# A change to a kernel

A Trainium2 kernel in raw Bass. Each change is traced through the code before it is run; then its result is given, and at the end why.

## The inputs

From the reference program:

~~~python
D_MODEL = 2048
BATCH = 1
SEQ = 512
DEPTH = 1
GRID_W = 64
CTX_LEN = 256
MIX_WIDTH = D_MODEL
HG_WIDTH = MIX_WIDTH // 2
DA_WIDTH = MIX_WIDTH - HG_WIDTH
HG_EXPAND = 128
HG_HEADS = HG_WIDTH // HG_EXPAND
HG_CHUNK = 64
DA_HEAD_DIM = 64
DA_V_DIM = 2 * DA_HEAD_DIM
DA_HEADS = DA_WIDTH // DA_V_DIM
Q_BLOCK = 128
ROPE_BASE = 10000.0
PEER_HEADS = 8
PEER_NKEYS = 128
PEER_EXPERTS = PEER_NKEYS * PEER_NKEYS
PEER_QDIM = 256
PEER_TOPK = 16
PEER_BLOCK = 128
RMS_EPS = 1e-6
IN_WIDTHS = (HG_WIDTH,) * 5 + (DA_WIDTH,) * 3
IN_COLS = sum(IN_WIDTHS)
IN_SPLITS = tuple(int(s) for s in np.cumsum(IN_WIDTHS)[:-1])
kernel_name = 'hybrid_hgrn2_diffattn_peer_block'
F32 = jnp.float32
_drawn_inputs = setup_inputs
def setup_inputs(seed: int = 0) -> dict:
    key = jax.random.key(seed)
    ks = jax.random.split(key, 22)
    L = DEPTH
    def nrm(k, shape, s):
        return jax.random.normal(k, shape, jnp.float32) * s
    return {
        'x': nrm(ks[0], (BATCH, SEQ, D_MODEL), 1.0),
        'c': nrm(ks[1], (BATCH, D_MODEL), 1.0),
        'ctx': nrm(ks[2], (BATCH, CTX_LEN, D_MODEL), 1.0),
        'c_ctx': nrm(ks[3], (D_MODEL,), 1.0),
        'w_ada': nrm(ks[4], (L, D_MODEL, 6 * D_MODEL), 0.5 * D_MODEL ** -0.5),
        'b_ada': nrm(ks[5], (L, 6 * D_MODEL), 0.01),
        'norm1_g': 1.0 + nrm(ks[6], (L, D_MODEL), 0.1),
        'w_in': nrm(ks[7], (L, D_MODEL, IN_COLS), D_MODEL ** -0.5),
        'hg_gamma': nrm(ks[8], (L + 1, 2, HG_WIDTH), 0.5),
        'hg_norm_g': 1.0 + nrm(ks[9], (L, HG_WIDTH), 0.1),
        'da_lambda_q1': nrm(ks[10], (L, DA_HEAD_DIM), 0.1),
        'da_lambda_k1': nrm(ks[11], (L, DA_HEAD_DIM), 0.1),
        'da_lambda_q2': nrm(ks[12], (L, DA_HEAD_DIM), 0.1),
        'da_lambda_k2': nrm(ks[13], (L, DA_HEAD_DIM), 0.1),
        'da_subln_g': 1.0 + nrm(ks[14], (L, DA_WIDTH), 0.1),
        'w_out': nrm(ks[15], (L, MIX_WIDTH, D_MODEL), MIX_WIDTH ** -0.5),
        'norm2_g': 1.0 + nrm(ks[16], (L, D_MODEL), 0.1),
        'peer_w_query': nrm(ks[17], (L, D_MODEL, PEER_HEADS * PEER_QDIM), D_MODEL ** -0.5),
        'peer_sub_keys': nrm(ks[18], (L, PEER_HEADS, 2, PEER_NKEYS, PEER_QDIM // 2), (PEER_QDIM // 2) ** -0.5),
        'peer_u': nrm(ks[19], (L, PEER_EXPERTS, D_MODEL), D_MODEL ** -0.5),
        'peer_v': nrm(ks[20], (L, PEER_EXPERTS, D_MODEL), 0.5),
        'final_norm_g': 1.0 + nrm(ks[21], (D_MODEL,), 0.1),
    }
def setup_inputs(seed=0):
    import zlib
    import numpy as np
    out = dict(_drawn_inputs(seed))
    spreads = {}
    factors = {'b_ada': 3.645,
     'hg_gamma': 6.391,
     'hg_norm_g': 3.222,
     'da_lambda_q1': 8.0,
     'da_lambda_q2': 3.856,
     'da_subln_g': 2.776}
    for name, (base, spread) in spreads.items():
        noise = np.random.default_rng([zlib.crc32(name.encode()), seed]).standard_normal(out[name].shape)
        drawn = base * np.exp(spread * noise) if base else spread * noise
        out[name] = __import__('jax').numpy.asarray(drawn.astype(out[name].dtype))
    for name, factor in factors.items():
        out[name] = (out[name] * factor).astype(out[name].dtype)
    return out
~~~

## The kernel

This version passes the check below. Parts that the changes do not touch are left out, as marked.

~~~python
import math
from contextlib import ExitStack
import numpy as np
import concourse.bass as bass
from concourse import mybir
F32 = mybir.dt.float32
F32R = mybir.dt.float32r
U8 = mybir.dt.uint8
U32 = mybir.dt.uint32
ALU = mybir.AluOpType
ACT = mybir.ActivationFunctionType
AX = mybir.AxisListType
P = 128
D = 2048
KT = D // P
SEQ = 512
CTX = 256
TOK = CTX + SEQ
HEADS = 8
# ... lines 20 to 33 left out
TOPK = 16
NKEYS = 128
E_TILES = NKEYS
PAIR = 2
def adaln_and_norm(nc, k, dram):
    with ExitStack() as ctx:
        sb = lambda n, s, d=F32: ctx.enter_context(nc.sbuf_tensor(n, s, d))
        pb = lambda n: ctx.enter_context(nc.psum_tensor(n, [P, 512], F32))
        sem = lambda n: k.semaphore(nc, n)
# ... lines 43 to 62 left out
        block = ctx.enter_context(nc.Block())
        chunks = ADA1 * P // 512
        @block.sync
        def _(sp):
            sp.dma_start(craw[:], dram["c"]).then_inc(s_small, 16)
            sp.dma_start(b_ada[:], dram["b_ada"][:, 0:ADA1]).then_inc(s_small, 16)
            sp.dma_start(g1[:], dram["norm1_g"]).then_inc(s_small, 16)
            sp.dma_start(k.ident[:], dram["ident"]).then_inc(s_small, 16)
            sp.dma_start(x[:, :, 0:CTX], dram["ctx"]).then_inc(s_c, 16)
            sp.dma_start(x[:, :, CTX:TOK], dram["x"]).then_inc(s_x, 16)
            with sp.Fori(0, chunks) as i:
                for s in range(4):
                    sp.wait_ge(s_adad, 4 * i + s + 1)
                    sp.dma_start(stage[s][:], dram["w_ada"][bass.ds(i, 1), :, s * UNIT:(s + 1) * UNIT].rearrange("a p n -> (a p) n")).then_inc(s_ada[s], 16)
        @block.gpsimd
        def _(pool):
            nc.gpsimd.memset(k.ones[:], 1.0).then_inc(s_ones, 1)
            nc.gpsimd.memset(k.eps[:], EPS).then_inc(s_ones, 1)
        @block.scalar
        def _(act):
            act.wait_ge(s_small, 64)
            nc.scalar.activation(csig[:], craw[:], ACT.Sigmoid).then_inc(s_sig, 1)
            act.wait_ge(s_c, 16)
            act.wait_ge(s_x, 16)
            for t in range(KT):
                if t >= 2:
                    act.wait_ge(s_sqd, t - 1)
                nc.scalar.activation(xsq[:, t % 2, :], x[:, t, :], ACT.Square).then_inc(s_sq, 1)
            act.wait_ge(s_ones, 2)
            act.wait_ge(s_sqd, KT)
            nc.scalar.activation(rstd[:, 0:CTX], ss_ctx[:, 0:CTX], ACT.Ln, bias=k.eps[:], scale=1.0 / D).then_inc(s_ln, 1)
            nc.scalar.activation(rstd[:, CTX:TOK], ss_lat[:], ACT.Ln, bias=k.eps[:], scale=1.0 / D).then_inc(s_ln, 1)
            act.wait_ge(s_ln, 2)
            nc.scalar.activation(rstd[:], rstd[:], ACT.Exp, scale=-0.5).then_inc(s_rstd, 1)
            act.wait_ge(s_gain, 1)
            for t in range(KT):
                act.wait_ge(s_xn, t + 1)
                for j, (a, b) in enumerate(((CTX, TOK), (0, CTX))):
                    nc.scalar.activation(x[:, t, a:b], x[:, t, a:b], ACT.Identity, bias=mod[:, t, j:j + 1],
                                         scale=gain[:, t, j:j + 1]).then_inc(s_h, 1)
        @block.vector
        def _(dve):
            dve.sem_inc(s_row, 2)
            dve.wait_ge(s_sig, 1)
            nc.vector.tensor_tensor(k.c_act[:], craw[:], csig[:], ALU.mult).then_inc(s_cact, 1)
            dve.wait_ge(s_rstd, 1)
            for c in range(chunks):
                for t in range(c * KT // chunks, (c + 1) * KT // chunks):
                    nc.vector.tensor_tensor(x[:, t, :], x[:, t, :], rstd[:], ALU.mult).then_inc(s_xn, 1)
# ... lines 112 to 122 left out
            for t in range(KT):
# ... lines 124 to 126 left out
                nc.vector.tensor_tensor(k.h_lo[:, t, :], x[:, t, :], k.h_hi[:, t, :].bitcast(F32), ALU.subtract).then_inc(s_lo, 1)
        @block.tensor
        def _(pe):
            pe.sem_inc(s_adad, 4)
            pe.wait_ge(s_ones, 2)
            for t in range(KT):
                pe.wait_ge(s_sq, t + 1)
                nc.tensor.matmul(ss_ctx[:, 0:CTX], k.ones[:], xsq[:, t % 2, 0:CTX], start=t == 0, stop=t == KT - 1)
                nc.tensor.matmul(ss_lat[:], k.ones[:], xsq[:, t % 2, CTX:TOK], start=t == 0, stop=t == KT - 1).then_inc(s_sqd, 1)
            pe.wait_ge(s_cact, 1)
            with pe.Fori(0, chunks // 2) as i:
                for c in range(2):
                    pe.wait_ge(s_row, 2 * i + c + 1)
                    for s in range(4):
                        pe.wait_ge(s_ada[s], 32 * i + 16 * c + 16)
                        for t in range(4):
                            last = nc.tensor.matmul(p_row[c][0:2, :], k.c_act[:, 4 * s + t, :], stage[s][:, t * 512:(t + 1) * 512],
                                                    start=s + t == 0, stop=s + t == 6)
                        last.then_inc(s_adad, 1)
            pe.wait_ge(s_row, chunks + 2)
            for t in range(ADA1):
                last = nc.tensor.matmul(p_col[:, 2 * t:2 * t + 2], row[:, t * P:(t + 1) * P], k.ident[0:2, 0:2],
                                        start=True, stop=True)
            last.then_inc(s_col, 1)
def input_projection(nc, k, dram):
    with ExitStack() as ctx:
        sb = lambda n, s, d=F32: ctx.enter_context(nc.sbuf_tensor(n, s, d))
        pb = lambda n: ctx.enter_context(nc.psum_tensor(n, [P, 512], F32))
        sem = lambda n: k.semaphore(nc, n)
# ... lines 156 to 163 left out
        s_w = [sem(f"p1_w_in{s}") for s in range(2)]
        s_a = [sem(f"p1_ada_in{s}") for s in range(2)]
        s_b = sem("p1_bias_in")
        s_hi, s_lo, s_mm, s_acc, s_modp, s_mod = (sem("p1_w_hi"), sem("p1_w_lo"), sem("p1_units_multiplied"),
                                                  sem("p1_ada_steps"), sem("p1_ada_columns"), sem("p1_mod"))
        s_lat, s_ctx = sem("p1_lat_banks_full"), sem("p1_ctx_banks_full")
        s_evl, s_evc = sem("p1_lat_banks_read"), sem("p1_ctx_banks_read")
        s_st = [sem("p1_lat_stored"), sem("p1_ctx_stored")]
        block = ctx.enter_context(nc.Block())
# ... lines 173 to 180 left out
        def _(sp):
            sp.dma_start(b_ada[:], dram["b_ada"][:, ADA1:ADA]).then_inc(s_b, 16)
            with sp.Fori(0, groups) as g:
                for u in range(4):
                    sp.wait_ge(s_lo, 4 * g + u + 1)
                    sp.dma_start(stage[u % 2][:], dram["w_in"][bass.ds(g, 1), :, u * UNIT:(u + 1) * UNIT].rearrange("a p n -> (a p) n")).then_inc(s_w[u % 2], 16)
                    sp.wait_ge(s_acc, 16 * g + 4 * u + 4)
                    sp.dma_start(ada[u % 2][:], dram["w_ada"][bass.ds(g + ADA1 // 4, 1), :, u * UNIT:(u + 1) * UNIT].rearrange("a p n -> (a p) n")).then_inc(s_a[u % 2], 16)
        @block.scalar
        def _(act):
# ... lines 191 to 196 left out
            for a, b, context in loops:
                with act.Fori(a // 2, b // 2) as gg:
                    for q in range(2):
                        g = 2 * gg + q
                        for c in range(4):
# ... lines 202 to 205 left out
                            act.dma_start(dram["proj_lat"][bass.ds(4 * g + c, 1)].rearrange("a p n -> (a p) n"), out[:, c, :]).then_inc(s_st[0], 16)
# ... lines 207 to 214 left out
                        nc.scalar.activation(k.mod2[:, bass.ds(4 * g, 4)], p_mod[:, 0:4], ACT.Copy).then_inc(s_mod, 1)
# ... lines 216 to 218 left out
        def _(dve):
            dve.sem_inc(s_lo, 2)
            dve.sem_inc(s_acc, 8)
            for a, b, context in loops:
                with dve.Fori(a // 2, b // 2) as gg:
                    for q in range(2):
                        for u in range(4):
# ... lines 226 to 230 left out
                            nc.vector.tensor_tensor(w_lo[s][:], stage[s][:], w_hi[s][:].bitcast(F32), ALU.subtract).then_inc(s_lo, 1)
                            dve.wait_ge(s_a[s], 64 * gg + (32 * q + 16 * (u // 2) + 16))
                            for t in range(4):
# ... lines 234 to 236 left out
                                if u + t == 0:
                                    dve.wait_ge(s_modp, 2 * gg + (q + 1))
                                    nc.vector.tensor_scalar(acc[q][:], w, c, None, ALU.mult).then_inc(s_acc, 1)
                                else:
                                    nc.vector.scalar_tensor_tensor(acc[q][:], w, c, acc[q][:], ALU.mult, ALU.add).then_inc(s_acc, 1)
# ... lines 242 to 245 left out
        def _(pe):
# ... lines 247 to 278 left out
def mixers(nc, k, dram):
    with ExitStack() as ctx:
        sb = lambda n, s, d=F32: ctx.enter_context(nc.sbuf_tensor(n, s, d))
        pb = lambda n, w: ctx.enter_context(nc.psum_tensor(n, [P, w], F32))
        sem = lambda n: k.semaphore(nc, n)
# ... lines 284 to 318 left out
        z = {n: sem("p2_" + n) for n in names.split()}
        s_in = [sem(f"p2_in{s}") for s in range(2)]
        block = ctx.enter_context(nc.Block())
# ... lines 322 to 343 left out
        def _(sp):
            for dst, name in ((perm, "rope_perm"), (cos, "rope_cos"), (sin, "rope_sin"),
                              (gamma, "hg_gamma"), (hgn, "hg_norm_g"), (dan, "da_subln_g")):
                sp.dma_start(dst[:], dram[name]).then_inc(z["const_in"], 16)
            sp.dma_start(mask_in, dram["level_masks"]).then_inc(z["const_in"], 16)
            sp.dma_start(lamv[:], dram["da_lambda"].to_broadcast([P, 4, 64])).then_inc(z["const_in"], 16)
            pl = dram["proj_lat"].rearrange("(a h) p n -> h p a n", a=8)
            pc = dram["proj_ctx"]
            for hh, h, par in heads(sp):
                W(sp, "done", 1, h, 1)
                sp.dma_start(lat[par][:], pl[bass.ds(h, 1)].rearrange("o p a n -> (o p) a n")).then_inc(s_in[par], 16)
                for a in range(5):
                    sp.dma_start(cx[par][:, a], pc[a, :, :, bass.ds(P * h, P)].rearrange("c p n -> p c n")).then_inc(s_in[par], 16)
        IN = 96
        @block.gpsimd
        def _(pool):
            pool.wait_ge(z["const_in"], 128)
            for hh, h, par in heads(pool):
                W(pool, "done", 1, h, 2)
                pool.wait_ge(s_in[par], IN * hh + IN)
                nc.gpsimd.tensor_tensor(kt[:, CTX:TOK], lat[par][:, DA_K], cos[:], ALU.mult).then_inc(z["cos"], 1)
                nc.gpsimd.tensor_tensor(qt[:], lat[par][:, DA_Q], cos[:], ALU.mult).then_inc(z["cos"], 1)
                W(pool, "cum", 2, h, 2)
                for l in range(LEVELS):
                    L = P >> (l + 1)
                    nb_ = P // (2 * L)
                    if l >= 2:
                        W(pool, "lv", 8, h, l)
                    o = lev[l % 2]
                    ref = [cumv(c, L, L, 1).to_broadcast([P, LT, nb_, L]) for c in range(2)]
                    nc.gpsimd.tensor_tensor(halfv(o[:, 0], L, 0), ref[0], cumv(0, L, 1, L), ALU.subtract)
                    nc.gpsimd.tensor_tensor(halfv(o[:, 0], L, 1), cumv(1, L, L, L), ref[1], ALU.subtract)
                    nc.gpsimd.tensor_tensor(halfv(o[:, 1], L, 0), ref[1], cumv(1, L, 0, L), ALU.subtract)
                    nc.gpsimd.tensor_tensor(halfv(o[:, 1], L, 1), cumv(0, L, L + 1, L), ref[0], ALU.subtract).then_inc(z["x"], 1)
                    if l == 1:
                        nc.gpsimd.tensor_tensor(kd[0][:], cum[0][:, :, P:P + 1].to_broadcast([P, NT, P]), cum[0][:, :, 1:P + 1], ALU.subtract).then_inc(z["kda"], 1)
                        nc.gpsimd.tensor_tensor(qi[1][:], cum[1][:, CT:NT, P:P + 1].to_broadcast([P, LT, P]), cum[1][:, CT:NT, 0:P], ALU.subtract).then_inc(z["qia"], 1)
        @block.scalar
        def _(act):
# ... lines 383 to 386 left out
            for hh, h, par in heads(act):
# ... lines 388 to 447 left out
                nc.scalar.activation(rd[:], A[:, 0:SEQ], ACT.Ln, bias=k.eps[:], scale=1.0 / P).then_inc(z["dln"], 1)
# ... lines 449 to 457 left out
        def _(dve):
# ... lines 459 to 464 left out
            v.tensor_tensor(gdiff[:], gamma[:, 0], gamma[:, 1], ALU.subtract).then_inc(z["lam_steps"], 1)
            v.tensor_tensor(lamp[:], lamv[:, 0:2], lamv[:, 2:4], ALU.mult).then_inc(z["ready"], 1)
            dve.wait_ge(z["lam_steps"], 2)
            v.tensor_scalar(omlb[:], lb[:], -1.0, 1.0, ALU.mult, ALU.add).then_inc(z["lam_steps"], 1)
# ... lines 469 to 471 left out
            v.tensor_tensor(neglam[:], lame[:, 1:2], lame[:, 0:1], ALU.subtract).then_inc(z["lam_steps"], 1)
            dve.wait_ge(z["lam_steps"], 6)
            v.tensor_scalar(neglam[:], neglam[:], -LAM_INIT, None, ALU.add).then_inc(z["lam_steps"], 1)
            v.tensor_scalar(dan[:], dan[:], 1.0 - LAM_INIT, None, ALU.mult).then_inc(z["lam_steps"], 1)
            dve.wait_ge(z["lam_steps"], 8)
            for hh, h, par in heads(dve):
# ... lines 478 to 480 left out
                v.tensor_tensor(q[:], lat[par][:, HG_Q], sq[:], ALU.mult).then_inc(z["q"], 1)
                W(dve, "sig", 6, h, 6)
                for d in range(2):
                    col = bass.ds(h, 1)
                    v.tensor_scalar(f[d][:], f[d][:], omlb[:, d, col], lb[:, d, col], ALU.mult, ALU.add).then_inc(z["f_steps"], 1)
                    W(dve, "f_steps", 2, h, d + 1)
                    v.tensor_scalar(key[d][:], f[d][:], -1.0, 1.0, ALU.mult, ALU.add).then_inc(z["key"], 1)
# ... lines 488 to 490 left out
                for j, bank in enumerate((E, F)):
                    v.tensor_tensor(ropet[:, j], bank[:], sin[:], ALU.mult).then_inc(z["rope_tmp"], 1)
# ... lines 493 to 502 left out
                def maxima(b):
# ... lines 504 to 508 left out
                    v.tensor_scalar(nb[:, 2 * b:2 * b + 2], nmx[:, 2 * b:2 * b + 2], 0.125, None, ALU.mult).then_inc(z["nb"], 1)
                def probs(b):
# ... lines 511 to 513 left out
                    v.tensor_tensor(rlam[:, b:b + 1], rinv[:, 2 * b + 1:2 * b + 2], neglam[:], ALU.mult).then_inc(z["inv"], 1)
                    W(dve, "inv", 8, h, 2 * b + 2)
                    v.tensor_scalar(ex[1][b % 2][:], ex[1][b % 2][:], rlam[:, b:b + 1], None, ALU.mult).then_inc(z["p_scaled"], 1)
                    W(dve, "p_scaled", 4, h, b + 1)
                    v.scalar_tensor_tensor(ex[0][b % 2][:], ex[0][b % 2][:], rinv[:, 2 * b:2 * b + 1], ex[1][b % 2][:], ALU.mult, ALU.add).then_inc(z["p"], 1)
                def operands(l):
# ... lines 520 to 524 left out
                    v.tensor_tensor(o[:, 1], o[:, 1], q[:], ALU.mult).then_inc(z["ab"], 1)
# ... lines 526 to 550 left out
                for d in range(2):
                    v.tensor_tensor(kd[d][:], kd[d][:], key[d][:].rearrange("p (t n) -> p t n", t=NT), ALU.mult).then_inc(z["kd"], 1)
# ... lines 553 to 564 left out
                v.scalar_tensor_tensor(gate[:], lat[par][:, HG_G], hgn[:, bass.ds(h, 1)], sg[:], ALU.mult, ALU.mult).then_inc(z["gate"], 1)
# ... lines 566 to 569 left out
                for j in range(5):
                    for d, u, t in ((0, uf[j], j), (1, ub[j], (1, 0, 5, 4, 3)[j])):
                        if j == 0:
                            last = v.tensor_copy(st[d][:, 0], u)
                        else:
                            last = v.scalar_tensor_tensor(st[d][:, j], st[d][:, j - 1], dc[d][:, t:t + 1], u, ALU.mult, ALU.add)
# ... lines 576 to 579 left out
                v.scalar_tensor_tensor(k.mix[:, bass.ds(h + HEADS, 1)].rearrange("p a n -> p (a n)"), E[:], dan[:, bass.ds(h, 1)], rd[:], ALU.mult, ALU.mult).then_inc(z["hmul"], 1)
                W(dve, "hrs", 1, h, 1)
                v.tensor_tensor(hgo[:], F[:], rh[:], ALU.mult).then_inc(z["hmul"], 1)
                W(dve, "hmul", 2, h, 2)
                W(dve, "gate", 1, h, 1)
                v.tensor_tensor(k.mix[:, bass.ds(h, 1)].rearrange("p a n -> p (a n)"), hgo[:], gate[:], ALU.mult).then_inc(z["done"], 1)
        @block.tensor
        def _(pe):
            mm, tr = nc.tensor.matmul, nc.tensor.transpose
            pe.wait_ge(z["const_in"], 128)
            for hh, h, par in heads(pe):
# ... lines 591 to 596 left out
                mm(E[:], perm[:], lat[par][:, DA_K], start=True, stop=True).then_inc(z["rot"], 1)
                mm(F[:], perm[:], lat[par][:, DA_Q], start=True, stop=True).then_inc(z["rot"], 1)
# ... lines 599 to 603 left out
                def scores(b):
                    if b >= 1:
                        W(pe, "e", 8, h, 2 * b)
                    for c, bank in enumerate((A, B)):
                        lanes = slice(64 * c, 64 * c + 64)
                        for lo, hi in ((0, 512), (512, TOK)):
                            last = mm(bank[:, lo:hi], qt[lanes, b * P:(b + 1) * P], kt[lanes, lo:hi], start=True, stop=True)
# ... lines 611 to 620 left out
                def attend(b):
                    W(pe, "tp_read", 4, h, b + 1)
                    for t in range(NT):
                        vt = cx[par][:, 4, t] if t < CT else iv[:, 1, t - CT]
                        last = mm(E[:, b * P:(b + 1) * P], vt, pt[b % 2][:, t * P:(t + 1) * P], start=t == 0, stop=t == NT - 1)
                    last.then_inc(z["pv"], 1)
                def level(l):
# ... lines 628 to 633 left out
                    for t in range(LT):
                        w = slice(t * P, (t + 1) * P)
                        a, b_ = (diag[:, w], q[:, w]) if l == 0 else (lev[(l - 1) % 2][:, 0, w], lev[(l - 1) % 2][:, 1, w])
                        last = mm(F[:, w], a, b_, start=True, stop=True)
# ... lines 638 to 670 left out
                mm(A[:, 0:SEQ], k.ones[:], sqd[:], start=True, stop=True).then_inc(z["dss"], 1)
                level(7)
                W(pe, "tkd_read", 2, h, 2)
                for j in range(5):
                    for d, t in ((0, j), (1, (1, 0, 5, 4, 3)[j])):
                        vt = cx[par][:, 2, t] if t < CT else iv[:, 0, t - CT]
                        out = B[:, d * 512 + j * P:d * 512 + (j + 1) * P] if j < 4 else A[:, 512 + d * P:512 + (d + 1) * P]
                        last = mm(out, kdt[d][:, t], vt, start=True, stop=True)
# ... lines 679 to 682 left out
                for t in range(LT):
                    w = slice(t * P, (t + 1) * P)
                    mm(F[:, w], iv[:, 0, t], sc[:, w], start=True, stop=False)
                    mm(F[:, w], st[0][:, t + 1], qi[0][:, t], start=False, stop=False)
                    last = mm(F[:, w], st[1][:, LT - t], qi[1][:, t], start=False, stop=True)
# ... lines 688 to 690 left out
                mm(E[:], k.ones[:], sqh[:], start=True, stop=True).then_inc(z["hss"], 1)
def output_and_query(nc, k, dram):
    with ExitStack() as ctx:
        sb = lambda n, s, d=F32: ctx.enter_context(nc.sbuf_tensor(n, s, d))
        pb = lambda n: ctx.enter_context(nc.psum_tensor(n, [P, 512], F32))
        sem = lambda n: k.semaphore(nc, n)
# ... lines 697 to 700 left out
        tmp = sb("x_delta", [P, 2, SEQ])
        xsq = sb("x1_sq", [P, 2, SEQ])
        rstd = sb("rstd2", [P, SEQ])
        p_out, p_ss = [pb(f"wo_out{s}") for s in range(4)], pb("ss2")
        names = "in mix_hi mix_lo hi lo mm ev x1 sq sqd ln rstd gain xn h h_hi h_lo qev"
        z = {n: sem("p3_" + n) for n in names.split()}
        s_w = [sem(f"p3_w_in{s}") for s in range(2)]
        block = ctx.enter_context(nc.Block())
# ... lines 709 to 711 left out
        def _(sp):
            sp.dma_start(k.x[:], dram["x"]).then_inc(z["in"], 16)
            sp.dma_start(g2n[:], dram["norm2_g"]).then_inc(z["in"], 16)
            for w_name, first in (("w_out", 0), ("w_query", G)):
                with sp.Fori(0, G) as g:
                    for u in range(4):
                        sp.wait_ge(z["lo"], 8 * g + (8 * first + 2 * u + 1))
                        sp.dma_start(stage[u % 2][:], dram[w_name][bass.ds(g, 1), :, u * UNIT:(u + 1) * UNIT].rearrange("a p n -> (a p) n")).then_inc(s_w[u % 2], 16)
        @block.gpsimd
        def _(pool):
            pool.wait_ge(z["in"], 32)
            with pool.Fori(0, G) as g:
                for c in range(4):
                    tile = bass.ds(4 * g + c, 1)
                    pool.wait_ge(z["ev"], 4 * g + c + 5)
                    nc.gpsimd.tensor_tensor(k.x[:, tile].rearrange("p a n -> p (a n)"), k.x[:, tile].rearrange("p a n -> p (a n)"),
                                            tmp[:, c % 2], ALU.add).then_inc(z["x1"], 1)
        @block.scalar
        def _(act):
            act.sem_inc(z["ev"], 4)
            act.wait_ge(z["in"], 32)
            with act.Fori(0, G) as g:
                for c in range(4):
                    act.wait_ge(z["mm"], 32 * g + (28 + c + 1 + 8))
                    act.wait_ge(z["x1"], 4 * g + c + 1)
                    nc.scalar.activation(tmp[:, c % 2], p_out[c][:], ACT.Copy, scale=k.mod2[:, bass.ds(4 * g + c, 1)]).then_inc(z["ev"], 1)
                for c in range(4):
                    act.wait_ge(z["x1"], 4 * g + c + 3)
                    act.wait_ge(z["sqd"], 4 * g + c + 1)
                    nc.scalar.activation(xsq[:, c % 2], k.x[:, bass.ds(4 * g + c, 1)].rearrange("p a n -> p (a n)"), ACT.Square).then_inc(z["sq"], 1)
# ... lines 742 to 749 left out
            with act.Fori(G, 2 * G) as g:
                for c in range(4):
                    act.wait_ge(z["mm"], 32 * g + (28 + c + 1 + 8))
                    act.wait_ge(z["h_lo"], KT)
                    nc.scalar.activation(k.q[:, bass.ds(4 * g + (c - 4 * G), 1)].rearrange("p a n -> p (a n)"), p_out[c][:], ACT.Copy).then_inc(z["ev"], 1)
        @block.vector
        def _(dve):
            v = nc.vector
            dve.sem_inc(z["lo"], 3)
            def split(g, u, j, first):
                n = 8 * first + 2 * u + j
                dve.wait_ge(s_w[u % 2], 32 * g + (32 * first + 16 * (u // 2) + 16))
                dve.wait_ge(z["mm"], 32 * g + (4 * n + 4))
# ... lines 763 to 765 left out
                v.tensor_tensor(w_lo[j][:], stage[u % 2][:, w], w_hi[j][:].bitcast(F32), ALU.subtract).then_inc(z["lo"], 1)
            for t in range(KT):
                v.tensor_copy(k.a_hi[:, t], k.mix[:, t]).then_inc(z["mix_hi"], 1)
                dve.wait_ge(z["mix_hi"], t + 1)
                v.tensor_tensor(k.a_lo[:, t], k.mix[:, t], k.a_hi[:, t].bitcast(F32), ALU.subtract).then_inc(z["mix_lo"], 1)
# ... lines 771 to 776 left out
            with dve.Fori(1, G) as g:
# ... lines 778 to 783 left out
            v.scalar_tensor_tensor(gain[:], k.mod2[:, 2 * KT:3 * KT], 1.0, g2n[:], ALU.add, ALU.mult).then_inc(z["gain"], 1)
            dve.wait_ge(z["rstd"], 1)
            for t in range(KT):
                v.tensor_tensor(k.q[:, t], k.x[:, t], rstd[:], ALU.mult).then_inc(z["xn"], 1)
                if t >= 1:
# ... lines 789 to 791 left out
                    v.tensor_tensor(k.a_lo[:, t - 1], k.q[:, t - 1], k.a_hi[:, t - 1].bitcast(F32), ALU.subtract).then_inc(z["h_lo"], 1)
# ... lines 793 to 795 left out
            v.tensor_tensor(k.a_lo[:, KT - 1], k.q[:, KT - 1], k.a_hi[:, KT - 1].bitcast(F32), ALU.subtract).then_inc(z["h_lo"], 1)
# ... lines 797 to 799 left out
            with dve.Fori(1, G) as g:
# ... lines 801 to 804 left out
        def _(pe):
            pe.sem_inc(z["mm"], 8)
            pe.sem_inc(z["sqd"], 2)
            pe.sem_inc(z["x1"], 2)
            def group(g, first, ready):
                for u in range(4):
                    for j in range(2):
# ... lines 812 to 814 left out
                        for c in range(4):
                            if u + j == 0:
                                pe.wait_ge(z["ev"], 4 * g + (4 * first + c + 1))
# ... lines 818 to 822 left out
                            last.then_inc(z["mm"], 1)
# ... lines 824 to 830 left out
            with pe.Fori(2, G) as g:
# ... lines 832 to 835 left out
            with pe.Fori(1, G) as g:
                group(g, G, None)
def retrieval(nc, k, dram):
    with ExitStack() as ctx:
        sb = lambda n, s, d=F32: ctx.enter_context(nc.sbuf_tensor(n, s, d))
        sem = lambda n: k.semaphore(nc, n)
        HJ = 2 * HEADS
        keys = sb("sub_keys", [P, HJ, NKEYS])
        s_sb = [sb(f"key_scores{s}", [P, HJ, NKEYS]) for s in range(2)]
# ... lines 845 to 849 left out
        hot = [sb(f"pick{j}", [P, HEADS * TOPK, TOPK]) for j in range(2)]
        res = sb("picked", [P, 3, HEADS * TOPK])
        gsum, ginv = sb("softmax_sum", [P, HEADS]), sb("softmax_inv", [P, HEADS])
        ps = [ctx.enter_context(nc.psum_tensor(f"p_scores{s}", [P, HJ * NKEYS // 2], F32)) for s in range(2)]
        pt = ctx.enter_context(nc.psum_tensor("p_picked", [P, 512], F32))
        names = ("turn in s ev m1 i1 r1 m2 i2 sif cand cm1 ci1 cr1 cm2 ci2 ab abf eq pick red gd ge gs gi g tr tread")
        z = {n: sem("p4_" + n) for n in names.split()}
        block = ctx.enter_context(nc.Block())
        LOW = -3.0e38
        @block.sync
        def _(sp):
            sp.dma_start(keys[:], dram["sub_keys"]).then_inc(z["in"], 16)
            sp.dma_start(iota16[:], dram["iota"][:, 0:TOPK]).then_inc(z["in"], 16)
        @block.tensor
        def _(pe):
            pe.wait_ge(z["in"], 32)
            def scores(t):
                for j in range(HJ):
                    half, col = j // HEADS, j % HEADS
                    if col == 0 and t > 0:
                        pe.wait_ge(z["ev"], 2 * t - 1 + half)
                    last = nc.tensor.matmul(ps[half][:, col * NKEYS:(col + 1) * NKEYS], k.q[:, j, t * P:(t + 1) * P],
                                            keys[:, j], start=True, stop=True)
                    if col == HEADS - 1:
                        last.then_inc(z["s"], 1)
            pe.sem_inc(z["tr"], 1)
            scores(0)
            for t in range(LT):
                if t + 1 < LT:
                    scores(t + 1)
                pe.wait_ge(z["red"], 2 * t + 2)
                pe.wait_ge(z["g"], t + 1)
                if t > 0:
                    pe.wait_ge(z["tread"], t)
                for j in range(3):
                    last = nc.tensor.transpose(pt[:, j * P:(j + 1) * P], res[:, j], k.ident[:])
                last.then_inc(z["tr"], 1)
        @block.scalar
        def _(act):
            def evacuate(t, s, first):
                if not first:
                    act.wait_ge(z["i2"], t - 1)
                for half in range(2):
                    act.wait_ge(z["s"], 2 * t + (half + 1))
                    nc.scalar.activation(s_sb[s][:, half * HEADS:(half + 1) * HEADS], ps[half][:].rearrange("p (a n) -> p a n", n=NKEYS),
                                         ACT.Copy).then_inc(z["ev"], 1)
            def finish(t):
                act.wait_ge(z["gd"], t + 1)
                nc.scalar.activation(res[:, 2], res[:, 2], ACT.Exp).then_inc(z["ge"], 1)
                act.wait_ge(z["tr"], t + 2)
                nc.scalar.activation(k.picked[:, :, bass.ds(t * P, P)], pt[:, 0:3 * P].rearrange("p (j n) -> p j n", j=3), ACT.Copy).then_inc(z["tread"], 1)
            evacuate(0, 0, True)
            evacuate(1, 1, True)
            finish(0)
            evacuate(2, 0, False)
            finish(1)
            evacuate(3, 1, False)
            finish(2)
            finish(3)
        @block.vector
        def _(dve):
# ... lines 911 to 938 left out
            with dve.Fori(0, LT // 2) as tt:
                for s in range(2):
                    t = 2 * tt + s
                    dve.wait_ge(z["ev"], 2 * t + 2)
# ... lines 943 to 945 left out
                    pair = sv[:].rearrange("p (h j) a -> p h j a", j=2)
                    shape = [P, HEADS, TOPK, TOPK]
                    v.tensor_tensor(cand[:].rearrange("p h (a b) -> p h a b", a=TOPK),
                                    pair[:, :, 0, :].rearrange("p h (a o) -> p h a o", o=1).to_broadcast(shape),
                                    pair[:, :, 1, :].rearrange("p h (o b) -> p h o b", o=1).to_broadcast(shape), ALU.add).then_inc(z["cand"], 1)
                    dve.wait_ge(z["cand"], t + 1)
                    dve.sem_inc(z["turn"], 1)
                    top16(t, "c", HEADS, lambda h: cand[:, h], lambda h: best[:, h], lambda h: ci[:, h])
                    flat = ci[:].rearrange("p h n -> p (h n)")
                    v.tensor_single_scalar(cab[:, 0], flat, 4, ALU.logical_shift_right)
                    v.tensor_single_scalar(cab[:, 1], flat, 15, ALU.bitwise_and).then_inc(z["ab"], 1)
                    dve.wait_ge(z["tr"], t + 1)
                    v.tensor_tensor(res[:, 2].rearrange("p (h n) -> p h n", n=TOPK), best[:], best[:, :, 0:1].to_broadcast([P, HEADS, TOPK]),
                                    ALU.subtract).then_inc(z["gd"], 1)
                    dve.wait_ge(z["ab"], t + 1)
                    v.tensor_copy(cabf[:], cab[:]).then_inc(z["abf"], 1)
                    dve.wait_ge(z["abf"], t + 1)
                    shape = [P, HEADS * TOPK, TOPK]
                    for j in range(2):
                        v.tensor_tensor(hot[j][:], cabf[:, j].rearrange("p (n o) -> p n o", o=1).to_broadcast(shape),
                                        iota16[:].rearrange("p (o a) -> p o a", o=1).to_broadcast(shape), ALU.is_equal).then_inc(z["eq"], 1)
                    for j in range(2):
                        dve.wait_ge(z["eq"], 2 * t + (j + 1))
                        by_head = hot[j][:].rearrange("p (h n) a -> p h n a", n=TOPK)
                        index = sif[:].rearrange("p (h j) (o a) -> p h j o a", j=2, o=1)[:, :, j]
                        v.tensor_tensor(by_head, by_head, index.to_broadcast([P, HEADS, TOPK, TOPK]), ALU.mult).then_inc(z["pick"], 1)
                    for j in range(2):
                        dve.wait_ge(z["pick"], 2 * t + (j + 1))
                        v.tensor_reduce(res[:, j], hot[j][:], AX.X, ALU.add).then_inc(z["red"], 1)
                    dve.wait_ge(z["ge"], t + 1)
                    w = res[:, 2].rearrange("p (h n) -> p h n", n=TOPK)
                    v.tensor_reduce(gsum[:], w, AX.X, ALU.add).then_inc(z["gs"], 1)
                    dve.wait_ge(z["gs"], t + 1)
                    v.reciprocal(ginv[:], gsum[:]).then_inc(z["gi"], 1)
                    dve.wait_ge(z["gi"], t + 1)
                    v.tensor_tensor(w, w, ginv[:].rearrange("p (h o) -> p h o", o=1).to_broadcast([P, HEADS, TOPK]), ALU.mult).then_inc(z["g"], 1)
def gate_matrix(nc, k, dram):
    with ExitStack() as ctx:
        sb = lambda n, s, d=F32: ctx.enter_context(nc.sbuf_tensor(n, s, d))
        sem = lambda n: k.semaphore(nc, n)
# ... lines 986 to 996 stand in the diff
        @block.sync
        def _(sp):
            sp.dma_start(iota[:], dram["iota"]).then_inc(z["in"], 16)
            with sp.Fori(0, SEQ // TB // 2) as b:
                for s in range(2):
                    sp.wait_ge(z["ev"], 2 * QB * b + (QB * (s + 1) + 4))
                    sp.dma_start(dram["gate"][:, :, bass.ds(2 * TB * b + TB * s, TB)].rearrange("a p n -> p a n"), gs[s][:]).then_inc(s_st[s], 16)
            for s in range(2):
                sp.wait_ge(s_st[s], 16 * (SEQ // TB // 2 + 1))
        @block.vector
        def _(dve):
            dve.wait_ge(z["in"], 16)
            with dve.Fori(0, SEQ // 16) as i:
                for s in range(4):
# ... lines 1011 to 1028 stand in the diff
            act.sem_inc(z["ev"], 4)
            act.sem_inc(s_st[0], 16)
            act.sem_inc(s_st[1], 16)
            with act.Fori(0, SEQ // TB // 2) as b:
                for r in range(2):
                    act.wait_ge(s_st[r], 16 * b + 16)
                    with act.Fori(0, QB // 4) as i:
                        for s in range(4):
                            act.wait_ge(z["mm"], 2 * QB * b + (QB * r + s + 5) + 4 * i)
                            out = gs[r][:, :, bass.ds(16 * i + 4 * s, QUAD)].rearrange("p a n -> p n a")
                            nc.scalar.activation(out, pg[s][:].rearrange("p (n a) -> p n a", n=QUAD), ACT.Copy).then_inc(z["ev"], 1)
def experts(nc, k, dram):
    with ExitStack() as ctx:
        sb = lambda n, s, d=F32: ctx.enter_context(nc.sbuf_tensor(n, s, d))
        pb = lambda n: ctx.enter_context(nc.psum_tensor(n, [P, 512], F32))
        sem = lambda n: k.semaphore(nc, n)
        HT = TILE // 2
        free = k.q[:].rearrange("p k n -> p (k n)")
        u_st = [free[:, s * HT:(s + 1) * HT] for s in range(2)]
        v_st = [free[:, s * HT:(s + 1) * HT] for s in range(2, 4)]
        u_hi, u_lo = [sb(f"u_hi{s}", [P, HT], F32R) for s in range(4)], [sb(f"u_lo{s}", [P, HT], F32R) for s in range(4)]
        v_hi, v_lo = [sb(f"v_hi{s}", [P, HT], F32R) for s in range(4)], [sb(f"v_lo{s}", [P, HT], F32R) for s in range(4)]
        gt = [free[:, 4 * HT + s * SEQ:4 * HT + (s + 1) * SEQ] for s in range(2)]
        af = [free[:, 4 * HT + s * SEQ:4 * HT + (s + 1) * SEQ] for s in range(2, 4)]
        a_hi, a_lo = [sb(f"act_hi{s}", [P, SEQ], F32R) for s in range(2)], [sb(f"act_lo{s}", [P, SEQ], F32R) for s in range(2)]
        pu, pv = [pb(f"p_u{s}") for s in range(2)], [pb(f"p_v{s}") for s in range(4)]
        names = "u_hi u_lo v_hi v_lo umm vmm act ga ahi alo ev"
        z = {n: sem("p6_" + n) for n in names.split()}
        s_u, s_v, s_g = ([sem(f"p6_{n}_in{s}") for s in range(2)] for n in "uvg")
        block = ctx.enter_context(nc.Block())
        N = E_TILES // PAIR
        def pairs(eng):
            with eng.Fori(0, N - 1) as i:
                yield i, False
            yield N - 1, True
        u_src = lambda i, j: dram["u"][bass.ds(2 * i + j // 2, 1), :, (j % 2) * HT:(j % 2 + 1) * HT].rearrange("a p n -> (a p) n")
        v_src = lambda i, j: dram["v"][bass.ds(2 * i + j % 2, 1), :, (j // 2) * HT:(j // 2 + 1) * HT].rearrange("a p n -> (a p) n")
        @block.sync
        def _(sp):
            def load_u(i, j, first=False):
                if not (first and j < 2):
                    sp.wait_ge(z["u_lo"], 4 * i + (j - 1))
                sp.dma_start(u_st[j % 2], u_src(i, j)).then_inc(s_u[j % 2], 16)
            for j in range(4):
                load_u(0, j, True)
            for i, last_pair in pairs(sp):
                for j in range(4):
                    sp.wait_ge(z["v_lo"], 4 * i + (j + 1))
                    sp.dma_start(v_st[j % 2], v_src(i, j)).then_inc(s_v[j % 2], 16)
                    if j < 2:
                        sp.wait_ge(z["ga"], 2 * i + (j + 1))
                        sp.dma_start(gt[j], dram["gate"][bass.ds(2 * i + j, 1)].rearrange("a p n -> (a p) n")).then_inc(s_g[j], 16)
                if not last_pair:
                    for j in range(4):
                        load_u(i + 1, j)
        @block.scalar
        def _(act):
# ... lines 1086 to 1110 left out
        def _(dve):
# ... lines 1112 to 1115 left out
            dve.sem_inc(z["ev"], 4)
            def u_low(i, j):
                dve.wait_ge(z["u_hi"], 4 * i + (j + 1))
                v.tensor_tensor(u_lo[j][:], u_st[j % 2], u_hi[j][:].bitcast(F32), ALU.subtract).then_inc(z["u_lo"], 1)
            def v_low(i, j):
                dve.wait_ge(z["v_hi"], 4 * i + (j + 1))
                v.tensor_tensor(v_lo[j][:], v_st[j % 2], v_hi[j][:].bitcast(F32), ALU.subtract).then_inc(z["v_lo"], 1)
            def weigh(i, a):
# ... lines 1124 to 1126 left out
                v.tensor_tensor(af[a], af[a], gt[a], ALU.mult).then_inc(z["ga"], 1)
# ... lines 1128 to 1130 left out
                v.tensor_tensor(a_lo[a][:], af[a], a_hi[a][:].bitcast(F32), ALU.subtract).then_inc(z["alo"], 1)
            for j in range(4):
                u_low(0, j)
            for i, last_pair in pairs(dve):
# ... lines 1135 to 1140 left out
                for m in range(KT):
                    dve.wait_ge(z["vmm"], 16 * i + (m + 17))
                    v.scalar_tensor_tensor(k.x[:, m], pv[m % 4][:], k.mod2[:, 3 * KT + m:3 * KT + m + 1], k.x[:, m], ALU.mult, ALU.add).then_inc(z["ev"], 1)
# ... lines 1144 to 1146 left out
        def _(pe):
            pe.sem_inc(z["umm"], 4)
            pe.sem_inc(z["vmm"], 16)
            with pe.Fori(0, N) as i:
# ... lines 1151 to 1161 left out
                for m0 in range(0, KT, 4):
                    for a in range(PAIR):
                        for m in range(m0, m0 + 4):
# ... lines 1165 to 1170 left out
                            if a == 0:
                                pe.wait_ge(z["ev"], 16 * i + (m + 1))
# ... lines 1173 to 1177 left out
def final_norm(nc, k, dram):
    with ExitStack() as ctx:
        sb = lambda n, s, d=F32: ctx.enter_context(nc.sbuf_tensor(n, s, d))
        sem = lambda n: k.semaphore(nc, n)
        fg, rstd, xsq = sb("final_g", [P, KT]), sb("rstd3", [P, SEQ]), sb("x2_sq", [P, KT, SEQ])
        ss = ctx.enter_context(nc.psum_tensor("ss3", [P, SEQ], F32))
        z = {n: sem("p7_" + n) for n in ("in", "sq", "ss", "ln", "rstd", "y", "st")}
        block = ctx.enter_context(nc.Block())
        @block.sync
        def _(sp):
            sp.dma_start(fg[:], dram["final_norm_g"]).then_inc(z["in"], 16)
            for q in range(4):
                sp.wait_ge(z["y"], 4 * q + 4)
                sp.dma_start(dram["out"][:, 4 * q:4 * q + 4], xsq[:, 4 * q:4 * q + 4]).then_inc(z["st"], 16)
            sp.wait_ge(z["st"], 64)
        @block.scalar
        def _(act):
            for t in range(KT):
                nc.scalar.activation(xsq[:, t], k.x[:, t], ACT.Square).then_inc(z["sq"], 1)
            act.wait_ge(z["ss"], 1)
            nc.scalar.activation(rstd[:], ss[:], ACT.Ln, bias=k.eps[:], scale=1.0 / D).then_inc(z["ln"], 1)
            act.wait_ge(z["ln"], 1)
            nc.scalar.activation(rstd[:], rstd[:], ACT.Exp, scale=-0.5).then_inc(z["rstd"], 1)
        @block.tensor
        def _(pe):
            for t in range(KT):
                pe.wait_ge(z["sq"], t + 1)
                last = nc.tensor.matmul(ss[:], k.ones[:], xsq[:, t], start=t == 0, stop=t == KT - 1)
            last.then_inc(z["ss"], 1)
        @block.vector
        def _(dve):
            dve.wait_ge(z["in"], 16)
            dve.wait_ge(z["rstd"], 1)
            for t in range(KT):
                nc.vector.scalar_tensor_tensor(xsq[:, t], k.x[:, t], fg[:, t:t + 1], rstd[:], ALU.mult, ALU.mult).then_inc(z["y"], 1)
class Shared:
    def __init__(self):
        self.semaphores = []
    def semaphore(self, nc, name):
# ... lines 1217 to 1223 left out
def program(nc, dram, upto=99):
    with ExitStack() as ctx:
# ... lines 1226 to 1237 left out
        k.mix = k.q = sb("mix_then_query", [P, KT, SEQ])
# ... lines 1239 to 1242 left out
        k.x, k.a_hi, k.a_lo = sb("x", [P, KT, SEQ]), sb("h2_hi", [P, KT, SEQ], F32R), sb("h2_lo", [P, KT, SEQ], F32R)
# ... lines 1244 to 1246 left out
        with ExitStack() as c1:
            k.picked = c1.enter_context(nc.sbuf_tensor("picked_t", [P, 3, SEQ], F32))
            retrieval(nc, k, dram)
            if upto == 4:
                return dump(nc, k.picked, dram["out"][:, 0:3])
# ... lines 1252 to 1256 left out
def dump(nc, src, dst):
    with nc.semaphore("dump") as s, nc.Block() as block:
        @block.sync
        def _(sp):
            sp.dma_start(dst, src[:]).then_inc(s, 16)
            sp.wait_ge(s, 16)
# ... lines 1263 to 1275 left out
def rope_tables():
    tok, feat = np.arange(SEQ), np.arange(P)
    n_freq = 16
    inv = 10000.0 ** (-np.arange(n_freq, dtype=np.float32) / n_freq)
    pos = np.where((feat % 64 < 32)[:, None], (tok // 64)[None, :], (tok % 64)[None, :]).astype(np.float32)
# ... lines 1281 to 1291 left out
def layout(inputs):
# ... lines 1293 to 1312 left out
    a["sub_keys"] = np.ascontiguousarray(np.asarray(inputs["peer_sub_keys"][0]).reshape(2 * HEADS, NKEYS, P).transpose(2, 0, 1))
    a["iota"] = np.tile(np.arange(NKEYS, dtype=np.float32), (P, 1))
# ... lines 1315 to 1318 left out
def kernel(**inputs):
# ... lines 1320 to 1324 left out
    dram["out"] = nc.dram_tensor("y_features", (P, KT, SEQ), F32, kind="ExternalOutput").ap()
    for name, shape in (("proj_lat", (IN_TILES, P, SEQ)), ("proj_ctx", (5, CT, P, HEADS * P)), ("gate", (NKEYS, NKEYS, SEQ))):
# ... lines 1327 to 1330 left out
    return np.ascontiguousarray(y.transpose(2, 1, 0)).reshape(1, SEQ, D)
~~~

## The check

Each version is built for the chip and then run in the instruction-level simulator with its race detector on. The run must end, and the outputs must be finite and agree with the reference within bounds. A version can fail by a data race, a semaphore race, a deadlock, NaN or inf, wrong values, a read of memory that it has not written, or a refusal by the build. The simulator fills memory that was never written with NaN and refuses most reads of bytes that still belong to an earlier tile.

## Change 1, to the kernel above

~~~diff
--- before.py
+++ after.py
@@ -986,11 +986,11 @@
         QUAD = 4
         iota = sb("iota128", [P, NKEYS])
         hots = k.q[:].rearrange("p k n -> p (k n)")[:, 0:8 * QUAD * NKEYS].rearrange("p (s n a) -> p s n a", n=QUAD, a=NKEYS)
-        hot1, hot2 = ([hots[:, 4 * j + s] for s in range(4)] for j in range(2))
+        hot1, hot2 = hots[:, 0:4], hots[:, 4:8]
         TB = 64
         gs = [sb(f"gate_block{s}", [P, NKEYS, TB]) for s in range(2)]
         pg = [ctx.enter_context(nc.psum_tensor(f"p_gate{s}", [P, 512], F32)) for s in range(4)]
-        z = {n: sem("p5_" + n) for n in ("in", "hot", "mm", "ev")}
+        z = {n: sem("p5_" + n) for n in ("in", "hot1", "diff2", "hot2", "mm", "ev")}
         s_st = [sem(f"p5_stored{s}") for s in range(2)]
         block = ctx.enter_context(nc.Block())
         QB = TB // QUAD
@@ -1011,18 +1011,30 @@
                     dve.wait_ge(z["mm"], 4 * i + s + 1)
                     for n in range(QUAD):
                         tok = bass.ds(16 * i + (4 * s + n), 1)
-                        nc.vector.tensor_scalar(hot2[s][:, n], iota[:], k.picked[:, 1, tok], None, ALU.is_equal)
-                        last = nc.vector.tensor_scalar(hot1[s][:, n], iota[:], k.picked[:, 0, tok], k.picked[:, 2, tok], ALU.is_equal, ALU.mult)
-                    last.then_inc(z["hot"], 1)
+                        last = nc.vector.tensor_scalar(hot1[:, s, n], iota[:], k.picked[:, 0, tok], k.picked[:, 2, tok], ALU.is_equal, ALU.mult)
+                    last.then_inc(z["hot1"], 1)
+                    dve.wait_ge(z["diff2"], 4 * i + s + 1)
+                    nc.vector.tensor_scalar(hot2[:, s], hot2[:, s], 0.0, None, ALU.is_equal).then_inc(z["hot2"], 1)
+        @block.gpsimd
+        def _(pool):
+            pool.wait_ge(z["in"], 16)
+            with pool.Fori(0, SEQ // 16) as i:
+                for s in range(4):
+                    pool.wait_ge(z["mm"], 4 * i + s + 1)
+                    second = k.picked[:, 1, bass.ds(16 * i + 4 * s, QUAD)].rearrange("p (n o) -> p n o", o=1)
+                    nc.gpsimd.tensor_tensor(hot2[:, s], second.to_broadcast([P, QUAD, NKEYS]),
+                                            iota[:].rearrange("p (o a) -> p o a", o=1).to_broadcast([P, QUAD, NKEYS]),
+                                            ALU.subtract).then_inc(z["diff2"], 1)
         @block.tensor
         def _(pe):
             pe.sem_inc(z["mm"], 4)
             with pe.Fori(0, SEQ // 16) as i:
                 for s in range(4):
-                    pe.wait_ge(z["hot"], 4 * i + s + 1)
+                    pe.wait_ge(z["hot1"], 4 * i + s + 1)
+                    pe.wait_ge(z["hot2"], 4 * i + s + 1)
                     pe.wait_ge(z["ev"], 4 * i + s + 1)
                     for n in range(QUAD):
-                        last = nc.tensor.matmul(pg[s][:, n * NKEYS:(n + 1) * NKEYS], hot2[s][:, n], hot1[s][:, n], start=True, stop=True)
+                        last = nc.tensor.matmul(pg[s][:, n * NKEYS:(n + 1) * NKEYS], hot2[:, s, n], hot1[:, s, n], start=True, stop=True)
                     last.then_inc(z["mm"], 1)
         @block.scalar
         def _(act):
~~~

### Trace

1. The diff, hunk by hunk.
   - Hunk 1a: `hot1, hot2` turn from lists of four views into slices `hots[:, 0:4]` and `hots[:, 4:8]` of the overlay on `k.q`.
   - Hunk 1b: semaphore `hot` is replaced by `hot1`, `diff2` and `hot2`.
   - Hunk 2a, vector: only the four `hot1[:, s, n]` operations remain, then a wait on `diff2` and one in-place `tensor_scalar` on `hot2[:, s]`.
   - Hunk 2b, a new gpsimd body: it waits on `in` and `mm`, reads `k.picked[:, 1, ...]` and `iota`, writes `hot2[:, s]` and increments `diff2`.
   - Hunk 2c, tensor: it waits on `hot1`, `hot2` and `ev`, and indexes the matmul operands as `hot2[:, s, n]` and `hot1[:, s, n]`.

2. Views. `k.q` is `[P, KT, SEQ]`, 8192 floats a partition. `hots` takes 8·4·128 = 4096 of them, shaped `[P, 8, 4, 128]`. Before, `hot1[s]` was `hots[:, s]` and `hot2[s]` was `hots[:, 4 + s]`. Now `hot1[:, s, n]` is row s and `hot2[:, s]` is row 4+s. For s=3, n=3, `hot1` covers floats 1920 to 2047, and `hot2[:, 3]` covers 3584 to 4095. These are the same bytes as before. The two halves are disjoint, and no space is added.

3. Names. Does anything still use `z["hot"]`? The whole phase is printed. Sync uses `in` and `ev`, scalar uses `mm` and `ev`, and tensor uses the new names. None asks for `hot`. The semaphore count of this phase rises from 6 to 8. Retrieval takes 30 or so through the same `k.semaphore`. The body of that helper is left out, so whether the total across phases is near the limit cannot be formed; two more is a small growth.

4. Gpsimd operands. Shapes: `k.picked[:, 1, bass.ds(16 * i + 4 * s, QUAD)]` is `[P, 4]`, rearranged to `[P, 4, 1]` and broadcast to `[P, 4, 128]`. `iota` is `[P, 128]`, made `[P, 1, 128]` and broadcast to the same shape. The output `hot2[:, s]` is `[P, 4, 128]`. All three match, and all are F32 in SBUF: `k.picked` is an `sbuf_tensor` and `hots` lies on `sb("mix_then_query", ...)`. The Trainium skill's GPSIMD engine reference bars that engine from PSUM only, and no operand is there. Partitions come from dim 0 with no later partition step. A dynamic slice as a gpsimd operand already stands in `output_and_query`, where `k.x[:, tile]` is built from the loop register. Broadcast inputs with a zero step already stand in the mixers' `ref`. Largest token index: i=31, s=3 gives 508..511, inside SEQ.

5. Values. The old line compared `iota` with `k.picked[:, 1, tok]` for tok = 16i+4s+n. The new subtraction gives `picked[tok] - iota[a]` at (n, a) with the same tok. For equal finite floats it is exactly 0.0; for unequal ones it is nonzero, since both are small index values and any difference is far above the subnormal range. Then `tensor_scalar(hot2[:, s], hot2[:, s], 0.0, None, ALU.is_equal)` makes 1 or 0. The result equals the old one-hot row. `hot1` keeps its weight multiply by `k.picked[:, 2, tok]`, and the matmul keeps `hot2` stationary and `hot1` moving, so key 2 is still on output partitions.

6. Who writes `iota` and `k.picked` before Pool reads them? `iota` comes by DMA with `then_inc(z["in"], 16)`, and Pool waits for 16, which is the full count. `k.picked` was written by scalar in the preceding Block of retrieval. The vector body here reads it with no semaphore of its own beyond `in` and `mm`, so order comes from the block boundary. Does that boundary hold Pool as well, given that retrieval has no gpsimd body? The builder's exit code is not printed. Pool additionally needs `mm >= 1`, whose first increment is `pe.sem_inc(z["mm"], 4)`, issued by tensor in this block. Mixers already start a gpsimd body whose input comes from a phase with no printed gpsimd body and write tensors of their own there. This rests on the boundary covering all engines, which is the ordinary meaning of consecutive Blocks but is not proven by a printed line.

7. First trips. Tensor brings `mm` to 4. Pool i=0: s=0..3 wait for 1..4, all met, and `diff2` goes to 1..4. Vector i=0, s=0: waits `mm >= 1`, writes four `hot1` rows, increments `hot1` to 1, waits `diff2 >= 1`, rewrites `hot2[:, 0]` and increments `hot2` to 1. Tensor i=0, s=0: needs `hot1 >= 1`, `hot2 >= 1` and `ev >= 1` (scalar seeded 4). It runs four matmuls and makes `mm` 5. Pool i=1, s=0 needs 5 and then overwrites `hot2[:, 0]`. Nothing waits in a circle.

8. Write after read on `hot2[:, s]`. Could Pool overwrite the slot while vector still reads it? Pool's next write there waits for `mm >= 4(i+1)+s+1`. That increment belongs to tensor's group (i, s), which waited for `hot2 >= 4i+s+1`, carried by the vector operation itself. So both vector's access and tensor's reads precede it. A middle trip, i=10, s=2: Pool waits 43; tensor's group (9, 2) brings `mm` to 4+39 = 43. Exact. Last trip, i=31, s=3: Pool and vector wait 128, and tensor's group (30, 3) gives 4+124 = 128.

9. Vector reading Pool's output: could `diff2` be met by an increment for another slot? Pool is the only incrementer and writes slots in order, so count 4i+s+1 is the completion for slot s of trip i. The GPSIMD reference says consecutive Pool instructions do not bar the eight cores from each other, but an instruction's semaphore increment follows all eight cores' completion. Consecutive Pool operations write different slots and read none of each other's output, so that warning finds no reader.

10. Same-engine hazards on vector. The in-place operation reads only Pool's bytes, behind a wait, and writes the exact range it reads, so a 2-port mode's halves line up element for element. The `hot1` rows before it are disjoint. The increment sits on the last of the four row writes, and the vector queue is strict FIFO, so count follows all four. Its inputs start at partition 0, so no quadrant hazard arises. A shared port with GpSimd only blocks one engine for the time of an instruction.

11. Semaphore races. `mm` now has three waiting engines, vector, Pool and scalar, but still one incrementer. `hot1` and `hot2` are incremented by vector only and waited on by tensor only. There is no clear in the phase, and final values are 128, 128, 128 and 132. All waits are monotone.

12. PSUM and the tail. Banks `pg[s]` are guarded as before: tensor waits `ev >= 4i+s+1` and scalar waits `mm`. Pool's last write is consumed by vector and tensor before the phase ends, so `experts` reusing `k.q` as DMA staging meets no late Pool access beyond what the block end already orders.

13. Weighing. No race, wrong index, illegal operand or cycle follows from the printed lines. The riskiest new access is Pool's overwrite of `hot2[:, s]` against tensor's and vector's use of it, closed by `pool.wait_ge(z["mm"], 4 * i + s + 1)` together with tensor's `pe.wait_ge(z["hot2"], 4 * i + s + 1)`. What remains open is the unseen semaphore helper and Pool's entry across the block boundary, both unlikely to bite. The forecast is that the version passes.

Verdict before the run: it passes the check (chance of passing: 90 in 100).

### Result

The version passed the check.

## Why change 1 passed

A near version was refused by the build:

~~~text
AssertionError: tensor_tensor on nc.gpsimd: is_equal with in0 dt.float32, in1 dt.float32 and out dt.float32 has no Pool-engine datapath: with a floating-point out the Pool engine runs only pow, or add, subtract and mult on floating-point inputs (neuron-cc: NCC_IBIR766 "the Pool engine only supports pow/add/subtract/mult for float TensorTensor", or NCC_IXCG966 / NCC_IXCG083 when in0 is a 32- or 64-bit integer); use nc.vector.tensor_tensor
  line 1338, in kernel: program(nc, dram)
  line 1262, in program: gate_matrix(nc, k, dram)
  line 1016, in gate_matrix: @block.gpsimd
  line 1023, in _: nc.gpsimd.tensor_tensor(hot2[s], second.to_broadcast([P, QUAD, NKEYS]),
~~~

From that version to this one (the hunks that bear on the fault; one other is left out):

~~~diff
--- before.py
+++ after.py
@@ -987,9 +987,9 @@
         iota = sb("iota128", [P, NKEYS])
         hots = k.q[:].rearrange("p k n -> p (k n)")[:, 0:8 * QUAD * NKEYS].rearrange("p (s n a) -> p s n a", n=QUAD, a=NKEYS)
-        hot1, hot2 = ([hots[:, 4 * j + s] for s in range(4)] for j in range(2))
+        hot1, hot2 = hots[:, 0:4], hots[:, 4:8]
         TB = 64
         gs = [sb(f"gate_block{s}", [P, NKEYS, TB]) for s in range(2)]
         pg = [ctx.enter_context(nc.psum_tensor(f"p_gate{s}", [P, 512], F32)) for s in range(4)]
-        z = {n: sem("p5_" + n) for n in ("in", "hot1", "hot2", "mm", "ev")}
+        z = {n: sem("p5_" + n) for n in ("in", "hot1", "diff2", "hot2", "mm", "ev")}
         s_st = [sem(f"p5_stored{s}") for s in range(2)]
         block = ctx.enter_context(nc.Block())
@@ -1012,6 +1012,8 @@
                     for n in range(QUAD):
                         tok = bass.ds(16 * i + (4 * s + n), 1)
-                        last = nc.vector.tensor_scalar(hot1[s][:, n], iota[:], k.picked[:, 0, tok], k.picked[:, 2, tok], ALU.is_equal, ALU.mult)
+                        last = nc.vector.tensor_scalar(hot1[:, s, n], iota[:], k.picked[:, 0, tok], k.picked[:, 2, tok], ALU.is_equal, ALU.mult)
                     last.then_inc(z["hot1"], 1)
+                    dve.wait_ge(z["diff2"], 4 * i + s + 1)
+                    nc.vector.tensor_scalar(hot2[:, s], hot2[:, s], 0.0, None, ALU.is_equal).then_inc(z["hot2"], 1)
         @block.gpsimd
         def _(pool):
@@ -1021,7 +1023,7 @@
                     pool.wait_ge(z["mm"], 4 * i + s + 1)
                     second = k.picked[:, 1, bass.ds(16 * i + 4 * s, QUAD)].rearrange("p (n o) -> p n o", o=1)
-                    nc.gpsimd.tensor_tensor(hot2[s], second.to_broadcast([P, QUAD, NKEYS]),
+                    nc.gpsimd.tensor_tensor(hot2[:, s], second.to_broadcast([P, QUAD, NKEYS]),
                                             iota[:].rearrange("p (o a) -> p o a", o=1).to_broadcast([P, QUAD, NKEYS]),
-                                            ALU.is_equal).then_inc(z["hot2"], 1)
+                                            ALU.subtract).then_inc(z["diff2"], 1)
         @block.tensor
         def _(pe):
~~~

The new work on gpsimd could most easily have broken on its operation. The build's message states the rule: with a floating-point out, the Pool engine runs only pow, or add, subtract and mult on floating-point inputs. The near version put `ALU.is_equal` in `nc.gpsimd.tensor_tensor` with float32 inputs and out, and was refused at that call.

Here the gpsimd call ends in `ALU.subtract).then_inc(z["diff2"], 1)`. The comparison with 0.0 moves to `nc.vector.tensor_scalar(hot2[:, s], hot2[:, s], 0.0, None, ALU.is_equal)`. Equal indices subtract to exactly 0.0 and unequal ones do not, so the one-hot rows keep their values.

The split adds a handoff. By the code, `dve.wait_ge(z["diff2"], 4 * i + s + 1)` holds vector until gpsimd has finished slot s, and tensor waits for `hot2`, which vector's in-place operation increments. Gpsimd rewrites the slot only after `pool.wait_ge(z["mm"], 4 * i + s + 1)`. For i=1, s=0 that is 5, which tensor's group (0, 0) reaches from the seed of 4, after it waited for vector's `hot2`. The rebuilt views cover the same bytes, and `hot1` and `hot2` are disjoint. Behaviour on the chip: not run.

The trace in hindsight. The forecast was right. Steps 5, 8 and 9 decided it: exact zeros, slot reuse through `mm`, and `diff2` with one incrementer. Step 4 left a gap: it checked memory, shapes and broadcasts but never asked whether gpsimd may run `ALU.subtract` on float32, the rule that refused the near version. The mixers lines it cited do use `ALU.subtract` there.

Step 6 has a false precedent: "Mixers already start a gpsimd body whose input comes from a phase with no printed gpsimd body". The printed mixers inputs `lat` and `cos` arrive by DMA within mixers' own block, behind `s_in` and `const_in`.

Steps 3 and 6 rested on the left-out semaphore helper and on unprinted block-exit behaviour. The pass shows that neither made this run fail. The other counts hold on recount.

To carry over. When an elementwise operation moves to gpsimd, check the ALU operation together with the dtypes of its inputs and out against what the Pool engine runs, besides memory and shapes. If it is split across two engines, check that the reader of the intermediate waits for its writer and that slot reuse waits for the last reader.
